# A change to a kernel

A Trainium2 kernel in raw Bass. Each change is traced through the code before it is run; then its result is given, and at the end why.

## The inputs

From the reference program:

~~~python
D_MODEL = 1024
BATCH = 1
SEQ = 1024
DEPTH = 1
CHUNK = 64
D_MIX = D_MODEL
ATT_HEADS = 8
ATT_KV_HEADS = 2
ATT_GROUP = ATT_HEADS // ATT_KV_HEADS
ATT_HEAD_DIM = 64
WINDOW = 128
WINDOW_CHUNKS = WINDOW // CHUNK
ML_HEADS = 4
ML_QK_DIM = 64
ML_V_DIM = 128
ML_CONV = 4
ML_F_BIAS_LO = 3.0
ML_F_BIAS_HI = 6.0
FFN_DIM = 2816
FFN_CONV = 3
EPS = 1e-6
ATT_Q_W = ATT_HEADS * ATT_HEAD_DIM
ATT_KV_W = ATT_KV_HEADS * ATT_HEAD_DIM
ML_QK_W = ML_HEADS * ML_QK_DIM
ML_V_W = ML_HEADS * ML_V_DIM
SPLIT_WIDTHS = (ATT_Q_W, ATT_KV_W, ATT_KV_W, ML_QK_W, ML_QK_W, ML_V_W, ML_V_W, ML_HEADS, ML_HEADS)
IN_W = ATT_Q_W + 2 * ATT_KV_W + 2 * ML_QK_W + 2 * ML_V_W + 2 * ML_HEADS
F_GATE_OFF = IN_W - ML_HEADS
kernel_name = 'hymba_swa_sink_mlstm_convffn'
_drawn_inputs = setup_inputs
def setup_inputs(seed: int = 0) -> dict:
    key = jax.random.key(seed)
    ks = jax.random.split(key, 16)
    f32 = jnp.float32
    def nrm(k, shape, scale):
        return jax.random.normal(k, shape, f32) * scale
    b_in = nrm(ks[3], (DEPTH, IN_W), 0.02)
    b_in = b_in.at[:, F_GATE_OFF:].add(jnp.linspace(ML_F_BIAS_LO, ML_F_BIAS_HI, ML_HEADS, dtype=f32))
    return {
        'x': nrm(ks[0], (BATCH, SEQ, D_MODEL), 1.0),
        'norm1_g': 1.0 + nrm(ks[1], (DEPTH, D_MODEL), 0.02),
        'w_in': nrm(ks[2], (DEPTH, D_MODEL, IN_W), D_MODEL ** -0.5),
        'b_in': b_in,
        'w_qk_conv': nrm(ks[4], (DEPTH, ML_CONV, 2 * ML_QK_W), ML_CONV ** -0.5),
        'b_qk_conv': nrm(ks[5], (DEPTH, 2 * ML_QK_W), 0.02),
        'attn_sinks': nrm(ks[6], (DEPTH, ATT_HEADS), 0.5),
        'g_att_out': 1.0 + nrm(ks[7], (DEPTH, ATT_Q_W), 0.02),
        'g_ml_out': 1.0 + nrm(ks[8], (DEPTH, ML_V_W), 0.02),
        'w_out': nrm(ks[9], (DEPTH, D_MIX, D_MODEL), D_MIX ** -0.5),
        'norm2_g': 1.0 + nrm(ks[10], (DEPTH, D_MODEL), 0.02),
        'w_up': nrm(ks[11], (DEPTH, D_MODEL, 2 * FFN_DIM), D_MODEL ** -0.5),
        'w_ffn_conv': nrm(ks[12], (DEPTH, FFN_CONV, 2 * FFN_DIM), FFN_CONV ** -0.5),
        'b_ffn_conv': nrm(ks[13], (DEPTH, 2 * FFN_DIM), 0.02),
        'w_down': nrm(ks[14], (DEPTH, FFN_DIM, D_MODEL), FFN_DIM ** -0.5),
        'final_g': 1.0 + nrm(ks[15], (D_MODEL,), 0.02),
    }
def setup_inputs(seed=0):
    import zlib
    import numpy as np
    out = dict(_drawn_inputs(seed))
    spreads = {}
    factors = {'b_qk_conv': 4.654,
     'attn_sinks': 8.0,
     'g_att_out': 5.317,
     'g_ml_out': 5.47,
     'norm2_g': 5.164,
     'b_ffn_conv': 5.125,
     'final_g': 2.866}
    for name, (base, spread) in spreads.items():
        noise = np.random.default_rng([zlib.crc32(name.encode()), seed]).standard_normal(out[name].shape)
        drawn = base * np.exp(spread * noise) if base else spread * noise
        out[name] = __import__('jax').numpy.asarray(drawn.astype(out[name].dtype))
    for name, factor in factors.items():
        out[name] = (out[name] * factor).astype(out[name].dtype)
    return out
~~~

## The kernel

This version passes the check below. Parts that the changes do not touch are left out, as marked.

~~~python
from contextlib import ExitStack
import concourse.bass as bass
from concourse import mybir
ALU = mybir.AluOpType
ACT = mybir.ActivationFunctionType
AX_X = mybir.AxisListType.X
F32 = mybir.dt.float32
F32R = mybir.dt.float32r
P = 128
D = 1024
S = 1024
NK = D // P
NT = S // P
HALF = 512
CHUNK = 64
NC = S // CHUNK
EPS = 1e-6
ATT_HEADS = 8
KV_HEADS = 2
HD = 64
ML_HEADS = 4
ML_QK = 64
ML_V = 128
ATT_SCALE = HD ** -0.5
ML_SCALE = ML_QK ** -0.5
# ... lines 26 to 31 left out
AQ, AK, AV, MQ, MK, MV, MO = 0, 4, 5, 6, 8, 10, 14
# ... lines 33 to 66 left out
def hymba_kernel(nc, x, norm1_g, w_in, b_in, w_qk_conv, b_qk_conv, attn_sinks, g_att_out, g_ml_out,
# ... lines 68 to 76 left out
    with ExitStack() as ctx:
# ... lines 78 to 83 left out
        def at(slot, name, shape, dt=F32, extra=0):
            return nc.alloc_sbuf_tensor_at(name, [P, *shape], dt, offset=base + slot * SLOT + extra)
# ... lines 86 to 96 left out
        zq = at(16, "zq", [NC, 4, CHUNK])
        x_in = at(16, "x_in", [NT, D])
        x_hat = at(24, "x_hat", [NT, D])
        junk0 = at(32, "junk0", [D])
        row_a = at(30, "row_a", [S])
        row_b = at(31, "row_b", [S])
        row_c = at(32, "row_c", [S])
        row_d = at(33, "row_d", [S])
        h2_hi_a = at(20, "h2_hi_a", [6, S], F32R)
        h2_b = at(30, "h2_b", [4, S], F32R)
        h2_lo_a = at(43, "h2_lo_a", [6, S], F32R)
        raw = at(34, "raw", [2, D])
        w_hi = [at(36 + 2 * s, f"w_hi{s}", [D], F32R) for s in range(2)]
# ... lines 110 to 123 stand in the diff
        decay = at(43, "decay", [ML_HEADS, S])
        qk_acc = at(47, "qk_acc", [2, S])
        reset = at(47, "reset", [S])
        ml_t = at(47, "ml_t", [2, ML_HEADS, P])
        gate_w = at(40, "gate_w", [NK, 2 * ML_HEADS])
        pair_rows = at(41, "pair_rows", [2, P])
        state = at(48, "state", [2, 2, ML_V + 1])
        q_inter = at(49, "q_inter", [2, S])
        h2_f = at(49, "h2_f", [NK, P])
        final_gb = at(50, "final_gb", [D])
        vec_rows = at(49, "vec_rows", [3, P])
        ysq = at(34, "ysq", [D])
        y = [at(s, f"y{n}", [D]) for n, s in enumerate([20, 21, 22, 23, 24, 25, 30, 31])]
# ... lines 137 to 141 left out
        eps = sb("eps", [P, 1])
        one = sb("one", [P, 1])
        ssq = sb("ssq", [P, NT])
        root = sb("root", [P, NT])
# ... lines 146 to 160 left out
        sq_att = sb("sq_att", [P, NC])
        sq_ml = sb("sq_ml", [P, NT, ML_HEADS])
        r_att0 = sb("r_att0", [P, NC])
        r_ml0 = sb("r_ml0", [P, NT * ML_HEADS])
        r_att = sb("r_att", [P, NC])
        r_ml = sb("r_ml", [P, NT, ML_HEADS])
        ss2 = sb("ss2", [P, NT, 2])
        ms2 = sb("ms2", [P, NT])
        ss3 = sb("ss3", [P, NT, 2])
        ms3 = sb("ms3", [P, NT])
        def column(name, n, k=1):
            c = VEC_ROWS[name] + n
            return vec[:, c:c + k]
# ... lines 174 to 180 stand in the diff
            gates_turned gates_t_ready carry_ready decay_arg decay_exp decay_made
            qk_tap qk_made q_inter_made
            wo_hi_made wo_split
            att_scored att_topped att_exped att_summed att_scaled att_v_turned att_v_made
            att_p_turned att_p_made att_done att_kept att_squared dve_step
            ml_scored ml_k_turned ml_v_turned ml_o_turned ml_summed ml_stated
            ml_gate_made ml_v_made ml_k_made ml_p_made ml_state_made ml_den ml_inv ml_divided ml_kept ml_squared ml_ones
            att_folded norm_rooted norm_made
            mix_scaled mix_turned mix_hi_made mix_lo_made out_done x1_added x1_squared x1_mean x1_rooted
            x1_rstd x1_scaled h2_turned h2_f_made h2_hi_made h2_lo_made
            ffn_hi_made ffn_split up_done conv_first conv_tap conv_made silu_made prod_made
            act_hi_made act_split down_done down_added final_g_loaded
            x2_squared x2_mean x2_rooted x2_rstd y_scaled y_made y2_made y_stored""".split()
# ... lines 194 to 206 left out
        def final_scale(i, half):
            c = slice(half * HALF, (half + 1) * HALF)
            return nc.vector.scalar_tensor_tensor(
                out=y[i][:, c].rearrange("p (c t) -> p c t", c=4), in0=x1(i, half), scalar=rstd[:, i:i + 1],
                in1=final_gb[:, c].rearrange("p (c t) -> p c t", c=4), op0=ALU.mult, op1=ALU.mult)
        def keys(n):
            return (0, CHUNK) if n == 0 else ((n - 1) * CHUNK, 2 * CHUNK)
        def x1(i, half):
            if half == 0:
                return zq[:, 2 * i:2 * i + 2, :, :].rearrange("p n j d -> p (n j d)").rearrange("p (c t) -> p c t", c=4)
            return z[:, MV:MV + 4, i * P:(i + 1) * P]
# ... lines 218 to 222 left out
        def _(sp):
# ... lines 224 to 227 left out
            for b in range(1, ZT + 1):
# ... lines 229 to 232 left out
                if j < 4:
                    for kv in range(KV_HEADS):
                        c = (j + 4 * kv) * HD
                        sp.dma_start(dst[:, :, kv * HD:(kv + 1) * HD], w_in_d[:, :, c:c + HD])\
# ... lines 237 to 241 left out
            for k in range(NK):
# ... lines 243 to 246 left out
                if k < 4:
                    kv, a = k // 2, k % 2
                    for pp in range(2):
                        r = (kv * 4 + 2 * pp + a) * HD
                        sp.dma_start(raw[pp * HD:(pp + 1) * HD, (k + 1) % 2, :], w_out_d[r:r + HD, :])\
# ... lines 252 to 255 left out
            for i in range(NT):
                if i < 2:
                    sp.wait_ge(s["ml_squared"], NT)
# ... lines 259 to 266 left out
            def load_group(g, last):
# ... lines 268 to 274 left out
                if not last:
# ... lines 276 to 296 left out
        def _(pool):
            nc.gpsimd.memset(ident[:, :], 0.0).then_inc(s["mem_made"], 1)
            nc.gpsimd.memset(eps[:, :], EPS).then_inc(s["mem_made"], 1)
            nc.gpsimd.memset(one[:, :], 1.0).then_inc(s["mem_made"], 1)
            r = VEC_ROWS
            pool.dma_start(vec_rows[0:NK, 0, :], norm1_g[0, :].rearrange("(n p) -> n p", p=P))\
                .then_inc(s["gain_loaded"], 16)
            pool.dma_start(gate_w[:, :, :], w_in_d[:, :, GATES:GATES + 2 * ML_HEADS]).then_inc(s["gate_w_loaded"], 16)
            pool.wait_ge(s["mem_made"], 1)
            nc.gpsimd.affine_select(out=ident[:, :], in_=ident[:, :], compare_op=ALU.not_equal, fill=1.0,
                                    base=0, pattern=[[-1, P]], channel_multiplier=1).then_inc(s["const_made"], 1)
            nc.gpsimd.memset(raw[:, 0, :], 0.0).then_inc(s["gate_w_cleared"], 1)
            nc.gpsimd.memset(fold[:, :], 0.0).then_inc(s["mem_made"], 1)
            nc.gpsimd.memset(pair_rows[0:ML_HEADS, :, :], 1.0).then_inc(s["mem_made"], 1)
            nc.gpsimd.memset(reset[:, :], 1.0).then_inc(s["mem_made"], 1)
            nc.gpsimd.memset(m_prev[:, :], 0.0).then_inc(s["mem_made"], 1)
            for kv in range(KV_HEADS):
                pool.dma_start(vec_rows[r["b_in"]:r["b_in"] + 4, 0, kv * HD:(kv + 1) * HD],
                               b_in[0, kv * 4 * HD:(kv + 1) * 4 * HD].rearrange("(c d) -> c d", d=HD))\
                    .then_inc(s["vec_loaded"], 16)
            pool.dma_start(vec_rows[r["b_in"] + 4:r["b_in"] + ZT, 0, :], b_in[0, 4 * P:ZT * P].rearrange("(n p) -> n p", p=P))\
                .then_inc(s["vec_loaded"], 16)
            for name, src in (("g2", norm2_g), ("g_ml", g_ml_out), ("b_qk", b_qk_conv),
                              ("b_ffn", b_ffn_conv)):
                rows = src.shape[1] // P
                pool.dma_start(vec_rows[r[name]:r[name] + rows, 0, :], src[0, :].rearrange("(n p) -> n p", p=P))\
                    .then_inc(s["vec_loaded"], 16)
            ga = g_att_out[0, :].rearrange("(v u a d) -> v a u d", v=2, u=2, a=2)
            for kv in range(2):
                pool.dma_start(vec_rows[r["g_att"] + 2 * kv:r["g_att"] + 2 * kv + 2, 0, :]
                               .rearrange("a (u d) -> a u d", u=2), ga[kv]).then_inc(s["vec_loaded"], 16)
            pool.dma_start(vec_rows[r["w_qk"]:r["w_qk"] + 4 * ML_TAPS, 0, :],
                           w_qk_conv[0].rearrange("t (n p) -> (t n) p", p=P)).then_inc(s["vec_loaded"], 16)
            for t in range(FFN_TAPS):
                row = t % 2 * 2 * FT
                pool.dma_start(vec_rows[row:row + 2 * FT, 1 + t // 2, :],
                               w_ffn_conv[0, t, :].rearrange("(n p) -> n p", p=P)).then_inc(s["vec_loaded"], 16)
            for a, col in ((0, 0), (32, ML_HEADS)):
                pool.dma_start(gate_b[a:a + ML_HEADS, :], b_in[0, GATES + col:GATES + col + ML_HEADS]
                               .rearrange("(n a) -> n a", a=1)).then_inc(s["small_loaded"], 16)
            pool.dma_start(sinks[:, :], attn_sinks[0, :].partition_broadcast(P)).then_inc(s["small_loaded"], 16)
            pool.wait_ge(s["mem_made"], 7)
            nc.gpsimd.memset(reset[:, 0:S:P], 0.0).then_inc(s["const_made"], 1)
            for n, off in enumerate((0, 64, -64)):
                if n:
                    pool.wait_ge(s["const_made"], 2 + n)
                nc.gpsimd.affine_select(out=fold[:, :], in_=fold[:, :], compare_op=ALU.not_equal, fill=1.0,
                                        base=off, pattern=[[-1, P]], channel_multiplier=1)\
                    .then_inc(s["const_made"], 1)
            nc.gpsimd.affine_select(out=pair_rows[0:ML_HEADS, :, :].rearrange("h r (e d) -> h r e d", e=2),
# ... lines 347 to 349 left out
                .then_inc(s["const_made"], 1)
            pool.wait_ge(s["x_turned"], 16)
            nc.gpsimd.memset(row_a[0:36, :], 0.0).then_inc(s["const_made"], 1)
            nc.gpsimd.memset(row_c[0:ML_HEADS, :], 0.0).then_inc(s["const_made"], 1)
# ... lines 354 to 359 left out
                pool.dma_start(decay[:, h, :], negmax_d[h, :].partition_broadcast(P))\
                  .then_inc(s["rows_spread"], 16)
                pool.dma_start(q_inter[(h % 2) * 64:(h % 2) * 64 + 64, h // 2, :],
                             inter_d[h, :].partition_broadcast(64)).then_inc(s["rows_spread"], 16)
            for i in range(NT):
                pool.wait_ge(s["decay_exp"], i + 1)
                d = decay[:, :, i * P:(i + 1) * P]
                nc.gpsimd.affine_select(out=d, in_=d, compare_op=ALU.is_ge, fill=0.0, base=0,
                                        pattern=[[0, ML_HEADS], [1, P]], channel_multiplier=-1)\
                    .then_inc(s["decay_made"], 1)
            for n in range(NC):
                _, kw = keys(n)
                pool.wait_ge(s["att_summed"], 3 * n + 3)
# ... lines 373 to 378 stand in the diff
                nc.gpsimd.tensor_tensor(y[i][:, HALF:], y[i][:, HALF:], final_gb[:, HALF:], ALU.mult)\
                    .then_inc(s["y2_made"], 1)
# ... lines 381 to 391 stand in the diff
                half, k = n // NK, n % NK
                if n == 0:
                    act.wait_ge(s["gain_ready"], 1)
                act.wait_ge(s["x_turned"], n + 1)
                nc.scalar.activation(h_hi[:, k, half * HALF:(half + 1) * HALF], x_bank(n), ACT.Copy,
                                     scale=column("g1", k)).then_inc(s["h_hi_made"], 1)
            def weight_high(b):
                if b == 0:
                    act.wait_ge(s["gate_w_spread"], 2)
                else:
                    act.wait_ge(raw_loaded[b % 2], RAW_COUNT[b])
                if b >= 2:
                    act.wait_ge(s["z_done"], b - 1)
# ... lines 405 to 407 left out
            def z_keep(b):
                act.wait_ge(s["z_done"], b + 1)
                src = pz[b % 2]
                if b == 0:
                    act.wait_ge(s["const_made"], 8)
                    act.wait_ge(s["small_loaded"], 48)
# ... lines 414 to 426 left out
                act.wait_ge(s["vec_ready"], 1)
# ... lines 428 to 431 left out
                if j < AK:
                    nc.scalar.activation(zq[:, :, j, :], src[:, :].rearrange("p (n t) -> p n t", t=CHUNK),
# ... lines 434 to 452 left out
            def att_exps(n):
                _, kw = keys(n)
                act.wait_ge(s["att_topped"], 3 * n + 3)
                if n >= 2:
                    act.wait_ge(s["att_p_turned"], n - 1)
                for j in range(4):
                    sc = bank[4 + j // 2][:, (j % 2) * P:(j % 2) * P + kw]
                    nc.scalar.activation(probs[:, n % 2, j, 0:kw], sc, ACT.Exp,
                                         bias=neg_top[:, n % 2, j:j + 1], scale=ATT_SCALE,
                                         accum_out=total[:, n % 2, j:j + 1])
                nc.scalar.activation(sink_e[:, n % 2, :], sink_arg[:, n % 2, :], ACT.Exp).then_inc(s["att_exped"], 1)
            def att_v_keep():
                act.wait_ge(s["att_v_turned"], 1)
                for c, dst in enumerate((att_va[:, 0:4, :], att_va[:, 4:8, :], att_vb[:, 0:4, :], att_vb[:, 4:7, :])):
                    w = dst.shape[1]
                    last = nc.scalar.activation(dst, bank[4 + c][:, 0:w * P].rearrange("p (n d) -> p n d", n=w),
# ... lines 469 to 483 stand in the diff
                nc.scalar.activation(wo_hi[:, k, :], raw[:, (k + 1) % 2, :], ACT.Copy, scale=gain)\
                    .then_inc(s["wo_hi_made"], 1)
# ... lines 486 to 491 stand in the diff
                nc.scalar.activation(ml_v[:, i % 2, :, 0:ML_V], bank[5].rearrange("p (h d) -> p h d", h=ML_HEADS),
                                     ACT.Copy).then_inc(s["ml_v_made"], 1)
            for b in range(ZT + 1):
                if b + 2 <= ZT:
                    weight_high(b + 2)
                if b == ATT_BLOCK - 1:
                    att_v_keep()
                for half in range(2):
                    n = att_step(b + 1, half)
                    if half == 1 and b == ATT_BLOCK - 2:
                        decay_exps()
                    if 0 <= n < NC:
                        att_exps(n)
                    if half == 0:
# ... lines 506 to 511 stand in the diff
                        for m in range(2):
                            silu_qk(conv_step(n) // 8 * 2 + m)
            def ml_gate_keep(i):
                act.wait_ge(s["ml_o_turned"], i + 1)
                if i == 0:
                    act.wait_ge(s["att_done"], NC)
                if i >= 2:
                    act.wait_ge(s["ml_kept"], i - 1)
                nc.scalar.activation(ml_gate[:, i % 2, :, :], bank[6].rearrange("p (h t) -> p h t", h=ML_HEADS),
                                     ACT.Sigmoid).then_inc(s["ml_gate_made"], 1)
            def ml_square(i):
# ... lines 523 to 531 stand in the diff
                nc.scalar.activation(r_ml0[:, i0 * ML_HEADS:i1 * ML_HEADS],
                                     sq_ml[:, i0:i1, :].rearrange("p i h -> p (i h)"), ACT.Sqrt,
                                     bias=eps[:, :], scale=1.0 / ML_V).then_inc(s["norm_rooted"], 1)
            wo_high(0)
            for i in range(NT):
                if i:
                    ml_v_keep(i)
# ... lines 539 to 546 stand in the diff
            norm_roots(0, NORM_TILES)
            act.wait_ge(s["att_folded"], 1)
            nc.scalar.activation(r_att0[:, :], bank[4][:, 0:NC], ACT.Sqrt, bias=eps[:, :],
                                 scale=1.0 / (ATT_HEADS * HD)).then_inc(s["norm_rooted"], 1)
            def mix_high(i):
                act.wait_ge(s["mix_turned"], i + 1)
                if i >= 2:
                    act.wait_ge(s["out_done"], 2 * (i - 1))
                nc.scalar.activation(mix_hi[i % 2][:, :, :].rearrange("p k t -> p (k t)"), pz[1][:, :], ACT.Copy)\
                    .then_inc(s["mix_hi_made"], 1)
            def h2_high(i):
                act.wait_ge(s["h2_f_made"], i + 1)
                t = slice(i * P, (i + 1) * P)
                nc.scalar.activation(h2_hi_a[:, :, t], h2_f[:, 0:6, :], ACT.Copy)
                nc.scalar.activation(h2_b[:, 0:2, t], h2_f[:, 6:8, :], ACT.Copy).then_inc(s["h2_hi_made"], 1)
            def x1_square(i, half):
                act.wait_ge(s["x1_added"], 2 * i + half + 1)
                nc.scalar.activation(x_again[:, i % 2, half * HALF:(half + 1) * HALF]
                                     .rearrange("p (c t) -> p c t", c=4), x1(i, half), ACT.Square,
                                     accum_out=ss2[:, i, half:half + 1]).then_inc(s["x1_squared"], 1)
            def x1_root(i):
                act.wait_ge(s["x1_mean"], i + 1)
                nc.scalar.activation(root[:, i:i + 1], ms2[:, i:i + 1], ACT.Sqrt, bias=eps[:, :], scale=1.0 / D)\
# ... lines 570 to 577 left out
            act.wait_ge(s["ml_squared"], NT)
# ... lines 579 to 591 left out
            def group(g, first, last):
# ... lines 593 to 625 left out
                if not last:
# ... lines 627 to 629 left out
                if not last:
# ... lines 631 to 638 left out
            for i in range(NT):
                if i:
                    act.wait_ge(s["x2_squared"], i)
                for half in range(2):
                    act.wait_ge(s["down_added"], 16 * (GROUPS - 1) + 2 * i + half + 1)
                    last = nc.scalar.activation(ysq[:, half * HALF:(half + 1) * HALF]
                                                .rearrange("p (c t) -> p c t", c=4), x1(i, half), ACT.Square,
                                                accum_out=ss3[:, i, half:half + 1])
                last.then_inc(s["x2_squared"], 1)
                act.wait_ge(s["x2_mean"], i + 1)
                nc.scalar.activation(root[:, i:i + 1], ms3[:, i:i + 1], ACT.Sqrt, bias=eps[:, :], scale=1.0 / D)\
# ... lines 650 to 655 left out
        def _(dve):
# ... lines 657 to 661 left out
            dve.wait_ge(s["gain_turned"], 1)
            nc.vector.tensor_copy(vec[:, 0:NK], bank[7][:, 0:NK]).then_inc(s["gain_ready"], 1)
            def spread_gates():
                dve.wait_ge(s["gate_w_loaded"], 16)
# ... lines 666 to 670 left out
            def x_scale(i):
                dve.wait_ge(s["x_rooted"], i + 1)
                nc.vector.reciprocal(rstd[:, i:i + 1], root[:, i:i + 1]).then_inc(s["x_rstd"], 1)
                dve.wait_ge(s["x_rstd"], i + 1)
                nc.vector.tensor_scalar(x_hat[:, i, :], x_in[:, i, :], rstd[:, i:i + 1], None, ALU.mult)\
                    .then_inc(s["x_scaled"], 1)
            def h_low(n):
# ... lines 678 to 680 left out
                nc.vector.scalar_tensor_tensor(out=h_lo[:, k, t], in0=x_bank(n), scalar=column("g1", k),
                                               in1=h_hi[:, k, t].bitcast(F32), op0=ALU.mult, op1=ALU.subtract)\
# ... lines 683 to 691 left out
            dve.wait_ge(s["vec_turned"], 3)
            nc.vector.tensor_copy(vec[:, NK:VEC_A], bank[4][:, NK:VEC_A])
            nc.vector.tensor_copy(vec[:, VEC_A:VEC_A + VEC_B], bank[5][:, 0:VEC_B])
            nc.vector.tensor_copy(vec[:, VEC_A + VEC_B:VECS], bank[6][:, 0:VEC_C]).then_inc(s["vec_ready"], 1)
# ... lines 696 to 705 left out
            def gate_sums(a, b, c, b32, c32, d32):
# ... lines 707 to 709 left out
                row(nc.vector.tensor_tensor_scan(d32, reset[32:36, :], b32, 0.0, ALU.mult, ALU.add), ROW_CUM)
# ... lines 711 to 714 left out
            def gate_maxima(a, b, c, d):
# ... lines 716 to 722 left out
                row(nc.vector.tensor_scalar(d, d, -1.0, None, ALU.mult), ROW_NEGMAX)
            def conv_tap(m):
# ... lines 725 to 727 left out
                if back == 0:
# ... lines 729 to 731 left out
                    nc.vector.tensor_scalar(qk_acc[:, n % 2, :], z[:, j, :], w, column("b_qk", n), ALU.mult,
                                            ALU.add).then_inc(s["qk_tap"], 1)
                else:
                    dve.wait_ge(s["qk_tap"], m)
                    nc.vector.scalar_tensor_tensor(out=qk_acc[:, n % 2, back:], in0=z[:, j, 0:S - back], scalar=w,
                                                   in1=qk_acc[:, n % 2, back:], op0=ALU.mult, op1=ALU.add)\
                        .then_inc(s["qk_tap"], 1)
            def scale_q(n):
                dve.wait_ge(s["qk_made"], n + 1)
                dve.wait_ge(s["rows_spread"], 16 * 8)
                nc.vector.scalar_tensor_tensor(out=q_inter[:, n, :], in0=q_inter[:, n, :], scalar=ML_SCALE,
                                               in1=z[:, MQ + n, :], op0=ALU.mult, op1=ALU.mult)\
                    .then_inc(s["q_inter_made"], 1)
            def decay_args():
# ... lines 746 to 750 left out
                for n in range(2):
                    last = nc.vector.tensor_copy(gates_t[:, n, :, :], turned[:, :, 32 * n:32 * n + ML_HEADS])
                last.then_inc(s["gates_t_ready"], 1)
# ... lines 754 to 759 left out
                dve.wait_ge(s["small_loaded"], 48)
                for a in range(2):
                    rows = slice(a * 64, (a + 1) * 64)
                    nc.vector.tensor_copy(sink[rows, :], sinks[rows, a:ATT_HEADS:2])
                    last = nc.vector.tensor_scalar(neg_sink[rows, :], sinks[rows, a:ATT_HEADS:2], -1.0, None,
                                                   ALU.mult)
                after(last)
            def att_top(n):
                _, kw = keys(n)
                u = n % 2
                dve.wait_ge(s["att_scored"], n + 1)
                for kv in range(KV_HEADS):
                    sc = bank[4 + kv][:, 0:256].rearrange("p (g t) -> p g t", g=2)[:, :, 0:kw]
                    last = nc.vector.tensor_reduce(top[:, u, 2 * kv:2 * kv + 2], sc, AX_X, ALU.max)
                last.then_inc(s["att_topped"], 1)
                dve.wait_ge(s["att_topped"], 3 * n + 1)
                nc.vector.scalar_tensor_tensor(out=neg_top[:, u, :], in0=top[:, u, :], scalar=-ATT_SCALE,
                                               in1=neg_sink[:, :], op0=ALU.mult, op1=ALU.min)\
# ... lines 778 to 790 left out
            def att_p_keep(n):
                _, kw = keys(n)
                u = n % 2
                dve.wait_ge(s["att_p_turned"], n + 1)
# ... lines 795 to 798 left out
            def att_keep(n):
                dve.wait_ge(s["att_done"], n + 1)
                nc.vector.tensor_copy(zq[:, n, :, :],
                                      bank[7][:, 0:256].rearrange("p (j d) -> p j d", j=4))\
                    .then_inc(s["att_kept"], 1)
            def wo_low(k):
                dve.wait_ge(s["wo_hi_made"], k + 1)
                gain = column("g_att", k) if k < 4 else column("g_ml", k - 4)
                nc.vector.scalar_tensor_tensor(out=wo_lo[:, k, :], in0=raw[:, (k + 1) % 2, :], scalar=gain,
                                               in1=wo_hi[:, k, :].bitcast(F32), op0=ALU.mult, op1=ALU.subtract)\
                    .then_inc(s["wo_split"], 1)
            def ml_ones():
                dve.wait_ge(s["att_done"], NC)
                for b in range(2):
                    last = nc.vector.memset(ml_v[:, b, :, ML_V:ML_V + 1], 1.0)
                last.then_inc(s["ml_ones"], 1)
            def ml_weigh(i):
# ... lines 816 to 819 left out
                for e in range(2):
                    last = nc.vector.scalar_tensor_tensor(
                        out=ml_p[:, i % 2, e, :, :], in0=bank[2 + e][:, 0:256].rearrange("p (r t) -> p r t", r=2),
                        scalar=ML_SCALE, in1=decay[:, e:ML_HEADS:2, i * P:(i + 1) * P], op0=ALU.mult, op1=ALU.mult)
                last.then_inc(s["ml_p_made"], 1)
# ... lines 825 to 827 left out
                w = decay[:, :, (i + 1) * P - 1:(i + 1) * P].to_broadcast([P, ML_HEADS, ML_QK])
                nc.vector.tensor_tensor(ml_k[:, i % 2, :].rearrange("p (h d) -> p h d", h=ML_HEADS),
                                        bank[4][:, 0:256].rearrange("p (h d) -> p h d", h=ML_HEADS), w, ALU.mult)\
                    .then_inc(s["ml_k_made"], 1)
            for b in range(ZT + 1):
                for half in range(2):
                    n = att_step(b + 1, half)
                    if 0 <= n < NC:
# ... lines 836 to 838 left out
                    if 0 <= n - 2 < NC:
                        att_p_keep(n - 2)
                    if 0 <= n - 3 < NC:
# ... lines 842 to 846 left out
                    if 0 <= n < NC:
# ... lines 848 to 856 left out
            def ml_carry(i):
# ... lines 858 to 861 left out
                for r in range(2):
                    new = state[:, (i + 1) % 2, r, :]
                    add = bank[7][:, r * 256:r * 256 + ML_V + 1]
                    if i == 0:
                        nc.vector.tensor_copy(new, add).then_inc(s["ml_state_made"], 1)
                    else:
                        nc.vector.scalar_tensor_tensor(out=new, in0=state[:, i % 2, r, :],
                                                       scalar=carry[:, r, i:i + 1], in1=add, op0=ALU.mult,
                                                       op1=ALU.add).then_inc(s["ml_state_made"], 1)
            def ml_out(i):
                u = i % 2
                dve.wait_ge(s["ml_summed"], i + 1)
                num = pz[0][:, :].rearrange("p (e c) -> p e c", e=2)[:, :, 0:2 * (ML_V + 1)]\
                    .rearrange("p e (r c) -> p e r c", r=2)
                d4 = den[:, u, :].rearrange("p (e r) -> p e r", e=2)
                nc.vector.scalar_tensor_tensor(out=d4, in0=num[:, :, :, ML_V], scalar=-1.0,
                                               in1=gates_t[:, 1, i, :].rearrange("p (r e) -> p e r", r=2),
                                               op0=ALU.mult, op1=ALU.max).then_inc(s["ml_den"], 1)
                dve.wait_ge(s["ml_den"], 2 * i + 1)
                nc.vector.tensor_tensor(d4, num[:, :, :, ML_V], d4, ALU.max).then_inc(s["ml_den"], 1)
# ... lines 882 to 895 stand in the diff
            def mix_scale(i):
                dve.wait_ge(s["norm_made"], 2 if i < NORM_TILES else 3)
                for n in (2 * i, 2 * i + 1):
                    v = zq[:, n, :, :]
                    nc.vector.tensor_scalar(v, v, r_att[:, n:n + 1], None, ALU.mult)
                v = z[:, MV:MV + 4, i * P:(i + 1) * P]
                nc.vector.tensor_tensor(v, v, r_ml[:, i, :].unsqueeze(2).to_broadcast([P, ML_HEADS, P]), ALU.mult)\
                    .then_inc(s["mix_scaled"], 1)
            def mix_low(i):
                dve.wait_ge(s["mix_hi_made"], i + 1)
                nc.vector.tensor_tensor(mix_lo[i % 2][:, :, :].rearrange("p k t -> p (k t)"), pz[1][:, :],
                                        mix_hi[i % 2][:, :, :].rearrange("p k t -> p (k t)").bitcast(F32),
                                        ALU.subtract).then_inc(s["mix_lo_made"], 1)
# ... lines 909 to 916 left out
            def x1_scale(i):
# ... lines 918 to 921 left out
                nc.vector.reciprocal(rstd[:, i:i + 1], root[:, i:i + 1]).then_inc(s["x1_rstd"], 1)
# ... lines 923 to 925 left out
                for half in range(2):
                    last = nc.vector.tensor_scalar(x_hat2[:, half * HALF:(half + 1) * HALF]
                                                   .rearrange("p (c t) -> p c t", c=4), x1(i, half),
                                                   rstd[:, i:i + 1], None, ALU.mult)
                last.then_inc(s["x1_scaled"], 1)
            def h2_low(i):
# ... lines 932 to 934 left out
                for half in range(2):
                    k = slice(half * 4, half * 4 + 4)
                    last = nc.vector.tensor_tensor(h2_f[:, k, :], h2_bank(i, half).rearrange("p (k t) -> p k t", k=4),
                                                   column("g2", half * 4, 4).unsqueeze(2).to_broadcast([P, 4, P]),
                                                   ALU.mult)
                last.then_inc(s["h2_f_made"], 1)
# ... lines 941 to 943 left out
                nc.vector.tensor_tensor(h2_b[:, 2:4, t], h2_f[:, 6:8, :], h2_b[:, 0:2, t].bitcast(F32), ALU.subtract)\
                    .then_inc(s["h2_lo_made"], 1)
            def up_low(m):
                dve.wait_ge(s["ffn_hi_made"], m + 1)
                nc.vector.tensor_tensor(w_lo[m][:, :], raw[:, m, :], w_hi[m][:, :].bitcast(F32), ALU.subtract)\
                    .then_inc(s["ffn_split"], 1)
            ml_carry(0)
            wo_low(0)
            for i in range(NT):
                if i + 1 < NT:
                    ml_weigh(i + 1)
                if i == NT - 1:
                    dve.wait_ge(s["norm_rooted"], 2)
# ... lines 957 to 969 stand in the diff
                if i + 1 < NT:
                    mix_low(i + 1)
                if i + 2 < NT:
                    mix_scale(i + 2)
                add_x(i, 0)
                if i == NT - 1:
                    up_low(0)
                if i >= 1:
                    h2_low(i - 1)
                add_x(i, 1)
                x1_scale(i)
            up_low(1)
            h2_low(NT - 1)
            def group(g, first, last):
# ... lines 984 to 987 left out
                def taps(m):
# ... lines 989 to 992 left out
                    nc.vector.scalar_tensor_tensor(out=dst[:, 1:], in0=pz[up][:, 0:S - 1],
                                                   scalar=vec[:, bass.ds(c + (VEC_A + 2 * FT), 1)], in1=dst[:, 1:],
                                                   op0=ALU.mult, op1=ALU.add).then_inc(s["conv_tap"], 1)
                    dve.wait_ge(s["conv_tap"], 4 * g + m + 1)
                    nc.vector.scalar_tensor_tensor(out=dst[:, 2:], in0=pz[up][:, 0:S - 2],
                                                   scalar=vec[:, bass.ds(c + VEC_A, 1)], in1=dst[:, 2:],
                                                   op0=ALU.mult, op1=ALU.add).then_inc(s["conv_made"], 1)
                def product(pair):
                    dve.wait_ge(s["silu_made"], 2 * g + pair + 1)
                    dve.wait_ge(s["conv_made"], 4 * g + 2 * pair + 2)
                    nc.vector.tensor_tensor(conv_g[:, pair, :], conv_g[:, pair, :], conv_u[:, pair, :], ALU.mult)\
# ... lines 1004 to 1022 left out
                if not last:
                    low(6, w_lo[0][:, :], w_hi[0][:, :])
                taps(2)
                if not last:
# ... lines 1027 to 1044 left out
            def finish(i):
# ... lines 1046 to 1049 left out
                nc.vector.reciprocal(rstd[:, i:i + 1], root[:, i:i + 1]).then_inc(s["x2_rstd"], 1)
# ... lines 1051 to 1060 left out
        def _(pe):
            mm = nc.tensor.matmul
            pe.wait_ge(s["const_made"], 1)
            pe.wait_ge(s["gain_loaded"], 16)
            nc.tensor.transpose(bank[7][:, 0:NK], vec_rows[0:NK, 0, :], ident[0:NK, 0:NK]).then_inc(s["gain_turned"], 1)
            def turn_x(i, features):
                pe.wait_ge(s["x_scaled"], i + 1)
                for k in features:
                    if i == 0 and k == NK - 1:
                        pe.wait_ge(s["gain_ready"], 1)
# ... lines 1071 to 1078 left out
            def project(dst, hi, lo, xs, halves=(0, 1), beside=None, parts_made=None):
                for k in range(NK):
# ... lines 1081 to 1086 left out
                    for w, v, first, last in ((hi, xh, k == 0, False), (hi, xl, False, False),
                                              (lo, xh, False, k == NK - 1)):
                        for h in halves:
                            ins = mm(dst[:, h * HALF:(h + 1) * HALF], w[:, c], v[:, h * HALF:(h + 1) * HALF],
                                     start=first, stop=last)
# ... lines 1092 to 1109 left out
            pe.wait_ge(s["vec_loaded"], 16 * 13)
            for n, rows in enumerate((VEC_A, VEC_B, VEC_C)):
                nc.tensor.transpose(bank[4 + n][:, 0:rows], vec_rows[0:rows, n, :], ident[0:rows, 0:rows])\
                    .then_inc(s["vec_turned"], 1)
# ... lines 1114 to 1146 left out
            def score(n):
# ... lines 1148 to 1152 left out
                for u in range(2):
                    for kv in range(KV_HEADS):
                        rows = slice(kv * HD, (kv + 1) * HD)
                        ins = mm(bank[4 + kv][:, u * P:u * P + kw],
                                 zq[rows, n, 2 * u:2 * u + 2, :].rearrange("p c t -> p (c t)"),
                                 z[rows, AK, k0:k0 + kw], start=True, stop=True)
                ins.then_inc(s["att_scored"], 1)
            def turn_probs(n):
# ... lines 1161 to 1166 left out
                ins.then_inc(s["att_p_turned"], 1)
            def attend(n):
                _, kw = keys(n)
                pe.wait_ge(s["att_p_made"], n + 1)
                if n:
                    pe.wait_ge(s["att_kept"], n)
                v = att_vb[:, n // 2 - 1, :] if n and n % 2 == 0 else att_va[:, n // 2, :]
                for j in range(4):
                    kv = j // 2
                    ins = mm(bank[7][:, j * HD:(j + 1) * HD], probs_t[0:kw, n % 2, j, :],
                             v[0:kw, kv * HD:(kv + 1) * HD], start=True, stop=True)
                ins.then_inc(s["att_done"], 1)
            def attention(block):
                def beside(half):
# ... lines 1181 to 1183 left out
                    if 0 <= n < NC:
                        score(n)
                    if 0 <= n - 3 < NC:
                        attend(n - 3)
                    if 0 <= n - 2 < NC:
# ... lines 1189 to 1192 left out
            def ml_score(i):
# ... lines 1194 to 1211 left out
                for h in range(ML_HEADS):
                    ins = nc.tensor.transpose(bank[5][:, h * P:(h + 1) * P], z[:, MV + h, t], ident[:, :])
                ins.then_inc(s["ml_v_turned"], 1)
            def ml_turn_gate(i):
                if i:
                    pe.wait_ge(s["ml_gate_made"], i)
# ... lines 1218 to 1223 left out
            def ml_state(i):
# ... lines 1225 to 1228 left out
                else:
                    pe.wait_ge(s["att_kept"], NC)
                for h in range(ML_HEADS):
                    rows = slice((h % 2) * 64, (h % 2) * 64 + 64)
                    ins = mm(bank[7][rows, (h // 2) * 256:(h // 2) * 256 + ML_V + 1],
                             ml_k[:, i % 2, h * ML_QK:(h + 1) * ML_QK], ml_v[:, i % 2, h, :], start=True, stop=True)
                ins.then_inc(s["ml_stated"], 1)
            def ml_sum(i):
                pe.wait_ge(s["ml_p_made"], i + 1)
                pe.wait_ge(s["ml_v_made"], i + 1)
                if i:
                    pe.wait_ge(s["ml_divided"], 2 * i)
                    pe.wait_ge(s["ml_state_made"], 2 * i)
                    pe.wait_ge(s["q_inter_made"], 2)
                for h in range(ML_HEADS):
                    rows = slice((h % 2) * 64, (h % 2) * 64 + 64)
                    c = (h % 2) * HALF + (h // 2) * (ML_V + 1)
                    dst = pz[0][:, c:c + ML_V + 1]
                    ins = mm(dst, ml_p[:, i % 2, h % 2, h // 2, :], ml_v[:, i % 2, h, :], start=True, stop=i == 0)
# ... lines 1248 to 1251 left out
            def turn_mix(i):
                pe.wait_ge(s["mix_scaled"], i + 1)
                if i:
                    pe.wait_ge(s["mix_lo_made"], i)
                for n in (2 * i, 2 * i + 1):
                    for kv in range(2):
                        dst = pz[1][:, 2 * kv * P:(2 * kv + 2) * P].rearrange("p (a t) -> p a t", a=2)
                        c = (n % 2) * CHUNK
                        nc.tensor.transpose(dst[:, :, c:c + CHUNK],
                                            zq[:, n, 2 * kv:2 * kv + 2, :].rearrange("p j d -> p (j d)"), ident[:, :])
                for h in range(ML_HEADS):
                    ins = nc.tensor.transpose(pz[1][:, (4 + h) * P:(5 + h) * P], z[:, MV + h, i * P:(i + 1) * P],
                                              ident[:, :])
                ins.then_inc(s["mix_turned"], 1)
# ... lines 1266 to 1285 left out
                    pe.wait_ge(s["h2_f_made"], i)
                for k in range(NK):
                    ins = nc.tensor.transpose(h2_bank(i, k // 4)[:, k % 4 * P:(k % 4 + 1) * P],
                                              x_hat2[:, k * P:(k + 1) * P], ident[:, :])
                ins.then_inc(s["h2_turned"], 1)
            for b in range(ATT_BLOCK, ZT + 1):
                z_block(b, attention(b))
            ml_turn_gate(0)
            ml_state(0)
            for i in range(NT):
                if i + 1 < NT:
                    ml_score(i + 1)
                    ml_turn_gate(i + 1)
                if i == NT - 1:
# ... lines 1300 to 1309 stand in the diff
                def beside():
                    if i:
                        turn_h2(i - 1)
                out_project(i, beside)
            def up(g, m):
                q = (0, 1, 2, 3)[m]
                pe.wait_ge(s["ffn_split"], 6 * g + q + 1)
                pe.wait_ge(s["conv_made"], 4 * g + m - 1)
                u = m % 2
                project(pz[u], w_hi[u], w_lo[u], h2).then_inc(s["up_done"], 1)
            def down_parts(dst, k, n, first, last):
                i, c = n // 2, slice((n % 2) * HALF, (n % 2 + 1) * HALF)
                ah, al = (v[:, k, i * P:(i + 1) * P] for v in (act_hi, act_lo))
                mm(dst, ah, wd_hi[:, k, c], start=first, stop=False)
                mm(dst, ah, wd_lo[:, k, c], start=False, stop=False)
                return mm(dst, al, wd_hi[:, k, c], start=False, stop=last)
# ... lines 1326 to 1395 left out
~~~

## The check

Each version is built for the chip and then run in the instruction-level simulator with its race detector on. The run must end, and the outputs must be finite and agree with the reference within bounds. A version can fail by a data race, a semaphore race, a deadlock, NaN or inf, wrong values, a read of memory that it has not written, or a refusal by the build. The simulator fills memory that was never written with NaN and refuses most reads of bytes that still belong to an earlier tile. The race detector takes semaphore waits and drains, with what follows from them, as order. Queue order serves between TensorE's matmuls and transposes, except in the row-tile case below; on another engine it does not order a compute instruction's write after an earlier compute instruction's read, whatever the distance. It also counts as data races, when nothing orders them, two engines on one PSUM bank and 32-partition quadrant, reads included; two matmuls from different row tiles of one tiling mode into one bank and quadrant; and two Pool instructions in which different Q7 cores both read or both write the same 16 partitions, the cores being counted from each operand's start partition. A wait on an engine's compute instruction covers its earlier compute instructions. Most reads of SBUF or PSUM bytes last written under another tensor's name are refused, padding included.

## Change 1, to the kernel above

~~~diff
--- before.py
+++ after.py
@@ -110,14 +110,15 @@
         w_lo = [at(37 + 2 * s, f"w_lo{s}", [D], F32R) for s in range(2)]
         mix_hi = [at(36 + 2 * s, f"mix_hi{s}", [NK, P], F32R) for s in range(2)]
         mix_lo = [at(37 + 2 * s, f"mix_lo{s}", [NK, P], F32R) for s in range(2)]
-        ml_v = at(20, "ml_v", [2, ML_HEADS, ML_V + 1])
-        ml_k = at(21, "ml_k", [2, ML_HEADS * ML_QK], extra=64)
+        ml_v = at(20, "ml_v", [2, ML_HEADS, ML_V + 1], extra=1024)
+        ml_k = at(21, "ml_k", [2, ML_HEADS * ML_QK], extra=1088)
         ml_p = at(39, "ml_p", [2, 2, 2, P])
         att_va = at(21, "att_va", [NT, P])
         att_vb = at(42, "att_vb", [NT - 1, P])
         probs = at(40, "probs", [2, 4, P])
         probs_t = at(41, "probs_t", [2, 4, P])
-        junk2 = at(40, "junk2", [512])
+        ml_squares = at(40, "ml_squares", [ML_HEADS, P])
+        att_squares = at(20, "att_squares", [4, HD])
         ml_gate = at(42, "ml_gate", [2, ML_HEADS, P])
         x_again = at(40, "x_again", [2, D])
         x_hat2 = at(42, "x_hat2", [D])
@@ -174,7 +175,7 @@
         pz = [ctx.enter_context(nc.psum_tensor(f"pz{s}", [P, 2 * HALF], F32)) for s in range(2)]
         pd = [ctx.enter_context(nc.psum_tensor(f"pd{s}", [P, HALF], F32)) for s in range(4)]
         bank = [pz[0][:, 0:HALF], pz[0][:, HALF:], pz[1][:, 0:HALF], pz[1][:, HALF:]] + [p[:, :] for p in pd]
-        names = """vec_loaded gain_loaded gain_turned gain_ready small_loaded gate_w_loaded const_made mem_made vec_turned vec_ready
+        names = """table_loaded vec_loaded gain_loaded gain_turned gain_ready small_loaded gate_w_loaded const_made mem_made vec_turned vec_ready
             x_squared x_mean x_rooted x_rstd x_scaled x_turned h_hi_made h_lo_made
             gate_w_cleared gate_w_spread z_hi_made z_split z_done z_evac
             gi_ready gf_ready f_abs f_exp f_ln row_step inter_made floor_made rows_stored rows_spread
@@ -373,6 +374,11 @@
                 p = probs[:, n % 2, :, 0:kw]
                 nc.gpsimd.tensor_tensor(p, p, inv[:, n % 2, :].unsqueeze(2).to_broadcast([P, 4, kw]), ALU.mult)\
                     .then_inc(s["att_scaled"], 1)
+            for i in range(NT):
+                pool.wait_ge(s["ml_divided"], 2 * i + 2)
+                pool.wait_ge(s["ml_gate_made"], i + 1)
+                nc.gpsimd.tensor_tensor(z[:, MV:MV + 4, i * P:(i + 1) * P], ml_t[:, i % 2, :, :],
+                                        ml_gate[:, i % 2, :, :], ALU.mult).then_inc(s["ml_kept"], 1)
             pool.wait_ge(s["final_g_loaded"], 16)
             for i in range(NT - 1):
                 pool.wait_ge(s["y_scaled"], i + 1)
@@ -381,11 +387,14 @@
         @block.scalar
         def _(act):
             act.wait_ge(s["mem_made"], 3)
+            nc.scalar.activation(root[:, 0:1], eps[:, :], ACT.Sqrt).then_inc(s["table_loaded"], 1)
             def x_square(i):
                 act.wait_ge(x_loaded[i], 16)
                 nc.scalar.activation(junk0[:, :], x_in[:, i, :], ACT.Square, accum_out=ssq[:, i:i + 1])\
                     .then_inc(s["x_squared"], 1)
                 act.wait_ge(s["x_squared"], i + 1)
+                if i == 0:
+                    act.wait_ge(s["table_loaded"], 1)
                 nc.scalar.activation(root[:, i:i + 1], ssq[:, i:i + 1], ACT.Sqrt, bias=eps[:, :], scale=1.0 / D)\
                     .then_inc(s["x_rooted"], 1)
             def h_high(n):
@@ -469,15 +478,13 @@
                                                 ACT.Copy)
                 last.then_inc(s["att_v_made"], 1)
             def att_square(n):
+                act.wait_ge(s["att_kept"], n + 1)
                 if n == 0:
-                    act.wait_ge(s["att_kept"], NC)
-                    act.wait_ge(s["att_p_turned"], NC)
+                    act.wait_ge(s["att_scored"], 5)
                 else:
                     act.wait_ge(s["att_squared"], n)
-                if n >= 6:
-                    act.wait_ge(s["ml_squared"], n // 3 - 1)
-                nc.scalar.activation(junk2[:, n % 2 * 256:(n % 2 + 1) * 256].rearrange("p (j d) -> p j d", j=4),
-                                     zq[:, n, :, :], ACT.Square, accum_out=sq_att[:, n:n + 1]).then_inc(s["att_squared"], 1)
+                nc.scalar.activation(att_squares[:, :, :], zq[:, n, :, :], ACT.Square,
+                                     accum_out=sq_att[:, n:n + 1]).then_inc(s["att_squared"], 1)
             def wo_high(k):
                 act.wait_ge(wo_loaded[(k + 1) % 2], WO_COUNT[k])
                 gain = column("g_att", k) if k < 4 else column("g_ml", k - 4)
@@ -486,6 +493,8 @@
             def ml_v_keep(i):
                 act.wait_ge(s["ml_v_turned"], i + 1)
                 act.wait_ge(s["ml_ones"], 1)
+                if i == 0:
+                    act.wait_ge(s["att_squared"], NC)
                 if i >= 2:
                     act.wait_ge(s["ml_stated"], i - 1)
                     act.wait_ge(s["ml_summed"], i - 1)
@@ -506,6 +515,8 @@
                         z_keep(b)
                         if b == 3:
                             gate_exps()
+                    if 0 <= n - 5 < NC:
+                        att_square(n - 5)
                     if n == 20:
                         ml_v_keep(0)
                     if n >= 0 and conv_step(n) in (7, 15):
@@ -523,9 +534,8 @@
                 act.wait_ge(s["ml_kept"], i + 1)
                 if i:
                     act.wait_ge(s["ml_squared"], i)
-                act.wait_ge(s["att_squared"], min(3 * i + 6, NC))
                 for h in range(ML_HEADS):
-                    last = nc.scalar.activation(junk2[:, h * P:(h + 1) * P], z[:, MV + h, i * P:(i + 1) * P], ACT.Square,
+                    last = nc.scalar.activation(ml_squares[:, h, :], z[:, MV + h, i * P:(i + 1) * P], ACT.Square,
                                                 accum_out=sq_ml[:, i, h:h + 1])
                 last.then_inc(s["ml_squared"], 1)
             def norm_roots(i0, i1):
@@ -539,8 +549,6 @@
                 ml_gate_keep(i)
                 if i + 1 < NK:
                     wo_high(i + 1)
-                for n in range(3 * i, min(3 * i + 3, NC)):
-                    att_square(n)
                 if 0 <= i - 1 < NORM_TILES:
                     ml_square(i - 1)
             act.wait_ge(s["ml_squared"], NORM_TILES)
@@ -882,14 +890,12 @@
                 dve.wait_ge(s["ml_den"], 2 * i + 2)
                 nc.vector.reciprocal(inv_den[:, u, :], den[:, u, :]).then_inc(s["ml_inv"], 1)
                 dve.wait_ge(s["ml_inv"], i + 1)
+                if i >= 2:
+                    dve.wait_ge(s["ml_kept"], i - 1)
                 for e in range(2):
                     nc.vector.tensor_tensor(ml_t[:, u, e:ML_HEADS:2, :], num[:, e, :, 0:ML_V],
                                             inv_den[:, u, 2 * e:2 * e + 2].unsqueeze(2).to_broadcast([P, 2, ML_V]),
                                             ALU.mult).then_inc(s["ml_divided"], 1)
-                dve.wait_ge(s["ml_divided"], 2 * i + 2)
-                dve.wait_ge(s["ml_gate_made"], i + 1)
-                nc.vector.tensor_tensor(z[:, MV:MV + 4, i * P:(i + 1) * P], ml_t[:, u, :, :],
-                                        ml_gate[:, u, :, :], ALU.mult).then_inc(s["ml_kept"], 1)
             def norms(i0, i1):
                 nc.vector.reciprocal(r_ml[:, i0:i1, :].rearrange("p i h -> p (i h)"),
                                      r_ml0[:, i0 * ML_HEADS:i1 * ML_HEADS]).then_inc(s["norm_made"], 1)
@@ -957,13 +963,13 @@
                     nc.vector.reciprocal(r_att[:, :], r_att0[:, :]).then_inc(s["norm_made"], 1)
                     norms(0, NORM_TILES)
                     mix_scale(0)
+                    mix_scale(1)
+                    mix_low(0)
                 ml_out(i)
                 if i + 1 < NK:
                     wo_low(i + 1)
                 if i + 2 < NT:
                     ml_carry(i + 1)
-            mix_low(0)
-            mix_scale(1)
             dve.wait_ge(s["norm_rooted"], 3)
             norms(NORM_TILES, NT)
             for i in range(NT):
@@ -1300,10 +1306,10 @@
                     pe.wait_ge(s["att_squared"], NC)
                     pe.wait_ge(s["ml_k_made"], NT)
                     mm(bank[4][:, 0:NC], fold[:, :], sq_att[:, :], start=True, stop=True).then_inc(s["att_folded"], 1)
+                    turn_mix(0)
                 ml_sum(i)
                 if i + 2 < NT:
                     ml_state(i + 1)
-            turn_mix(0)
             for i in range(NT):
                 if i + 1 < NT:
                     turn_mix(i + 1)
~~~

### Trace

1. The diff, hunk by hunk.
 - Layout: `ml_v` moves to slot 20 + 1024 and `ml_k` to slot 21 + 1088. `junk2` becomes `ml_squares` (slot 40) and `att_squares` (slot 20).
 - A semaphore `table_loaded` is added.
 - Pool: eight gate products into `z[:, MV:MV + 4, ...]`, incrementing `ml_kept`.
 - ScalarE: a first `Sqrt` into `root[:, 0:1]`, and a wait in `x_square(0)`.
 - `att_square`: new waits, new target.
 - `ml_v_keep(0)`: waits on `att_squared`.
 - Block loop: `att_square(n - 5)`.
 - `ml_square`: one wait dropped, new target.
 - The tile loop's `att_square` calls are dropped.
 - `ml_out`: a wait on `ml_kept` is added; the product and its two waits leave.
 - VectorE tail: `mix_scale(1)` and `mix_low(0)` move before `ml_out(7)`.
 - PE: `turn_mix(0)` moves before `ml_sum(7)`.

2. Layout. `x_in` at slot 16 needs 32 KiB and `x_hat` starts at 24, so a slot is 4096 bytes. `ml_v` is 2·4·129·4 = 4128 bytes: from 20:1024 to 21:1056. `ml_k` is 2048 bytes, 21:1088 to 21:3136. `att_squares` is 4·64·4 = 1024 bytes, 20:0 to 20:1024. These three are disjoint. `ml_squares` is 2048 bytes at 40:0.

3. Is slot 20 free when `att_square(0)` writes it? The definition of `z` is left out. `zq` at 16 with four blocks, `att_va` at 21 and the x1 halves in `MV` fit `z` starting at slot 16, with `AK` in slot 20. Bytes 0..1023 are then keys 0..255. `score(4)` reads keys 192..319 and `score(5)` starts at 256. `act.wait_ge(s["att_scored"], 5)` therefore covers scores 0 to 4, the last readers of those bytes. The number is exact. Nothing reads `att_squares`, and each later write waits `att_squared >= n`.

4. Do `ml_v` and `ml_k` overrun live values? `ml_v` covers keys 256 onward and `att_va` rows 0 to 2. `ml_ones` waits `att_done >= NC`, and `ml_v_keep(0)` waits `ml_ones`; `att_done` at 16 follows every score and every attend. `ml_k` now reaches `att_va` row 6, read last by `attend(13)`; before, it reached row 4. The waits at the head of `ml_weigh` are left out. The visible product reads the transposed k in bank 4, which `score(15)` also writes, so `ml_score(0)` must not turn k into that bank before score 15 is consumed. `attend(13)` is issued at step 16. Where `ml_score(0)` sits is unprinted; the printed `n == 20` for `ml_v_keep(0)` points to a place later than that. No printed line shows a conflict.

5. `att_square` schedule. ScalarE at step n handles n-5. VectorE keeps chunk n-3 at step n, so `att_kept >= n - 4` is met two steps earlier, and the wait does not run ahead of its producer. First trip: n=5 waits `att_kept` 1 and `att_scored` 5. Middle: n=12, chunk 7, `att_kept` 8 and `att_squared` 7. Last: n=20, chunk 15, `att_kept` 16. In that same step `ml_v_keep(0)` waits `att_squared` 16, and the call stands below `att_square(15)`, so its producer is already queued. No cycle.

6. `ml_squares` lies on `probs`. The removed `att_p_turned >= NC` was what protected that memory from PE reads. What remains? `ml_gate_keep(0)` waits `att_done >= NC` on ScalarE ahead of `ml_square(0)`. `attend(15)` waits `att_p_made` 16, which follows the turning of chunk 15, and Pool's scaling precedes the turning. The order survives. `x_again` reuses slot 40 after `ml_squared >= NT`.

7. The table touch. `mem_made >= 3` precedes it, so `eps` is written; `Sqrt` without a bias tensor has the form that `sink_e` already uses. The second write of `root[:, 0:1]` waits `table_loaded` 1 in `x_square(0)`, which orders the two writes. One increment meets one threshold.

8. Pool's product. `z`, `ml_t` and `ml_gate` are SBUF, so the Trainium skill's rule that GpSimd cannot touch PSUM is met. Shapes are [P, 4, 128] throughout; all operands start at partition 0. Trip 0 waits `ml_divided` 2 and `ml_gate_made` 1; trip 4 waits 10 and 5; trip 7 waits 16 and 8. PE's transposes of the old `z` values precede `ml_sum(i)` through `ml_v_made`, hence `ml_divided`. Reuse of `ml_t`: `ml_out(2)` waits `ml_kept` 1, `ml_out(7)` waits 6, each covering Pool's read of that half. `ml_gate_keep(i)` waits `ml_kept >= i - 1` as well.

9. Does VectorE now touch `z` unordered after Pool? `mix_scale(i)` waits `norm_made`, produced after `norm_rooted`; ScalarE rooted after `ml_squared >= NORM_TILES`, and each `ml_square(i)` waited `ml_kept >= i + 1`. For the later tiles the root must follow `ml_squared >= NT`, whose wait is printed. `x_hat2` on slot 42 is behind `norm_rooted` 3 in the same way, so Pool's last read of `ml_gate` is covered.

10. The moved `turn_mix(0)` writes banks 2 and 3. Their last reader is `ml_weigh(7)`, issued on VectorE at i=6; PE waits `mix_scaled` 1, raised later on VectorE, which covers it. `ml_sum(7)` uses `pz[0]`, other banks. `mix_low(0)` writes slot 37 and `mix_high(0)` slot 36, while `ml_p` is slot 39, still needed by `ml_sum(7)`: no overlap. `turn_mix(1)` still waits `mix_lo_made` 1.

11. Can the tail close a cycle? VectorE now waits in `mix_low(0)` for `mix_hi_made` 1 before `ml_out(7)`. PE raises `mix_turned` 1 without needing `ml_out(7)`. ScalarE must then reach `mix_high(0)` without first running `ml_square(7)`, which needs `ml_kept` 8, hence `ml_out(7)`. The calls of `mix_high(0)` and the last `ml_square` are in left-out lines. With the opposite order this would hang. VectorE's old order, `mix_low(0)` before `norm_rooted` 3, is compatible with `mix_high(0)` coming first, but does not prove it. `norm_rooted` 2 itself needs only `att_folded`, issued before `turn_mix(0)`.

12. Forecast. Every printed overlap is closed by a wait. The riskiest new access is `att_squares` over the keys, closed by `act.wait_ge(s["att_scored"], 5)`. The residual risk is the hang of step 11, then the `ml_k` reach of step 4, both resting on unprinted lines. A pass is expected.

Verdict before the run: it passes the check (chance of passing: 70 in 100).

### Result

The version passed the check.

## Why change 1 passed

A near version failed with a data race:

~~~text
RaceCondition: Single-core race (core 0)
WRITE(ml_v_80) without proper synchronization with prior op WRITE(att_squares_88) which is Activation instruction #185, but this WRITE is only synchronized with Activation instructions through #182.
Prior Instruction I-822 : ACT Activation wait:S[att_squared]>=13 out=[dt.float32@att_squares_88_set:[[256, 128], [1, 256]], dt.float32@sq_att_set+13:[[16, 128], [1, 1]]] in=[dt.float32@zq_60_set+3328:[[4096, 128], [1, 256]], 0, 1, 0] func=ActivationFunctionType.Square  update:S[att_squared]++1
Current Instruction I-1811 : DVE Memset wait:S[att_done]>=16 out=[dt.float32@ml_v_80_set+128:[[1032, 128], [129, 4]]] mode=Const constant=1065353216 
~~~

From that version to this one:

~~~diff
--- before.py
+++ after.py
@@ -111,6 +111,6 @@
         mix_hi = [at(36 + 2 * s, f"mix_hi{s}", [NK, P], F32R) for s in range(2)]
         mix_lo = [at(37 + 2 * s, f"mix_lo{s}", [NK, P], F32R) for s in range(2)]
-        ml_v = at(20, "ml_v", [2, ML_HEADS, ML_V + 1])
-        ml_k = at(21, "ml_k", [2, ML_HEADS * ML_QK], extra=64)
+        ml_v = at(20, "ml_v", [2, ML_HEADS, ML_V + 1], extra=1024)
+        ml_k = at(21, "ml_k", [2, ML_HEADS * ML_QK], extra=1088)
         ml_p = at(39, "ml_p", [2, 2, 2, P])
         att_va = at(21, "att_va", [NT, P])
~~~

The easiest place to break is the scratch output of `att_square`. It now runs inside the block loop, while VectorE goes ahead to `ml_ones`. That memset waits only `dve.wait_ge(s["att_done"], NC)`, which does not reach ScalarE's last squares. The later `att_squared` wait in `ml_v_keep(0)` stands on ScalarE and does not hold VectorE back.

What keeps this version right is therefore the address: `ml_v = at(20, "ml_v", [2, ML_HEADS, ML_V + 1], extra=1024)`. `att_squares` is 4·64·4 = 1024 bytes, so it ends where `ml_v` begins.

In the near version `ml_v` had no `extra`. The memset's first element, 128, lies at byte 512 of slot 20, inside `att_squares`. The message names this pair: I-822 is `att_square(13)` (wait `att_squared` >= 13, output `sq_att+13`), and I-1811 is the memset waiting `att_done` >= 16, synchronized with Activation only through #182 while the square is #185. A late square could overwrite that 1.0.

The rule is in the check and the message: writes by two engines to the same bytes need an order. In the kernel before the change the squares went to `junk2` in slot 40, away from `ml_v`. `ml_k` moves along because `ml_v` now ends at 21:1056; at `extra=64` it would overlap. No chip run is shown.

The trace in hindsight. Step 2 decided it: `ml_v`, `ml_k` and `att_squares` are disjoint. The trace did not note that `att_done` leaves `ml_ones` unordered against the last squares, and named the key reads as the riskiest place instead.

Step 6, "what protected that memory from PE reads": the same `att_square(0)` also waited `att_kept` >= 16, which follows `att_done` 16 and so the turning of chunk 15.

Step 11, "needs only `att_folded`": the second `norm_rooted` increment also stands after `act.wait_ge(s["ml_squared"], NORM_TILES)` and `norm_roots(0, NORM_TILES)`.

Steps 4, 9 and 11 rested partly on left-out lines. The pass settles in the simulator the two doubts left open: no hang at `mix_low(0)`, and no race over `ml_k` on `att_va` row 6.

To carry over. When a compute engine's scratch writes move earlier and into SBUF shared with another buffer, check every write of another compute engine to that buffer that is to come after them, a small memset included: either waits or drains order it after the scratch writes, or its byte range must be disjoint from them.
